# A change to a kernel

A Trainium2 kernel in Tile. Each change is traced through the code before it is run; then its result is given, and at the end why.

## The inputs

From the reference program:

~~~python
D_MODEL = 1024
BATCH = 1
SEQ = 256
DEPTH = 2
D_FF = 2816
EPS = 1e-6
FOURIER_GROUPS = 8
FOURIER_GROUP_DIM = 128
FOURIER_WIDTH = FOURIER_GROUPS * FOURIER_GROUP_DIM
DIL_PAIRS = ((128, 1), (512, 4), (2048, 16))
DIL_HEADS_PER_GROUP = 2
DIL_HEAD_DIM = 64
DIL_HEADS = DIL_HEADS_PER_GROUP * len(DIL_PAIRS)
DIL_WIDTH = DIL_HEADS * DIL_HEAD_DIM
DIL_OUT_WIDTH = DIL_HEADS_PER_GROUP * DIL_HEAD_DIM
DIFF_HEADS = 4
DIFF_HEAD_DIM = 64
DIFF_QK_WIDTH = DIFF_HEADS * 2 * DIFF_HEAD_DIM
DIFF_V_DIM = 2 * DIFF_HEAD_DIM
DIFF_V_WIDTH = DIFF_HEADS * DIFF_V_DIM
SUBLN_EPS = 1e-5
Q_BLOCK = 128
IN_WIDTH = FOURIER_WIDTH + 3 * DIL_WIDTH + 2 * DIFF_QK_WIDTH + DIFF_V_WIDTH
N_BRANCHES = 3
NUM_BUCKETS = 32
MAX_DISTANCE = 1024
N_BIAS_HEADS = DIL_HEADS + DIFF_HEADS
NEG_INF = -1e30
DEPTH_2 = 1
MOBA_HEADS = 8
MOBA_HEAD_DIM = 128
MOBA_WIDTH = MOBA_HEADS * MOBA_HEAD_DIM
MOBA_BLOCK = 256
MOBA_TOPK = 3
MOBA_QCHUNK = 32
ROPE_DIM = MOBA_HEAD_DIM // 4
ROPE_THETA = 500000.0
def setup_inputs(seed=0):
    out = dict(first_inputs(seed))
    for name, value in second_inputs(seed + 1).items():
        if name != "x":
            out[name + "_2"] = value
    return out
def setup_inputs(seed=0):
    import zlib
    import numpy as np
    out = dict(_drawn_inputs(seed))
    spreads = {}
    factors = {}
    for name, (base, spread) in spreads.items():
        noise = np.random.default_rng([zlib.crc32(name.encode()), seed]).standard_normal(out[name].shape)
        drawn = base * np.exp(spread * noise) if base else spread * noise
        out[name] = jnp.asarray(drawn.astype(out[name].dtype))
    for name, factor in factors.items():
        out[name] = (out[name] * factor).astype(out[name].dtype)
    return out
~~~

## The kernel

This version passes the check below. Parts that the changes do not touch are left out, as marked.

~~~python
import math
import numpy as np
import concourse.bacc as bacc
import concourse.bass as bass
import concourse.tile as tile
from concourse import mybir
from concourse.bass_utils import run_bass_kernel_spmd
FT = mybir.dt.float32
FR = mybir.dt.float32r
BF = mybir.dt.bfloat16
I32 = mybir.dt.int32
AF = mybir.ActivationFunctionType
OP = mybir.AluOpType
AX = mybir.AxisListType
PSUM = bass.MemoryType.PSUM
S, D, L = 256, 1024, 2
DFF = 2816
# ... lines 18 to 24 stand in the diff
def first_interleaved(w, blocks):
    return [ks(w, 4 * h, 4 * h + 4, a, b) for h in range(2) for a, b in blocks]
# ... lines 27 to 36 left out
    tiles = [(d, k, 512 * n, 512 * n + 512) for n in range(2) for k in range(22)]
# ... lines 38 to 69 left out
def dense_chunks():
    out = []
    for l in range(L):
        out += ffn_chunks(*(("w_ffn1_" + s, l) for s in ("gate", "up", "down")))
        out += mixer_chunks(l)
        out += ffn_chunks(*(("w_ffn2_" + s, l) for s in ("gate", "up", "down")))
    return out + second_chunks()
def width(chunk):
    return sum(c1 - c0 for _, _, c0, c1 in chunk)
def constants():
# ... lines 80 to 111 left out
    for i, h in enumerate(GLA_LEVELS):
        mid = t // (2 * h) * 2 * h + h
        ex[i] = np.where(t >= mid, (s >= mid) & (s <= t), (s > t) & (s < mid))
        mk[:, i] = (s // (2 * h) == t // (2 * h)) & (s % (2 * h) < h) & (t % (2 * h) >= h)
    ex[7], ex[8] = s > t, s <= t
# ... lines 117 to 123 stand in the diff
def cols(v):
    v = np.asarray(v)
    return np.ascontiguousarray(np.moveaxis(v.reshape(*v.shape[:-1], -1, 128), -1, 0))
def layout(a):
    o = {}
    parts = []
    for ch in dense_chunks():
        rows = [a[w][l][128 * k:128 * k + 128, c0:c1] for (w, l), k, c0, c1 in ch]
        parts.append(np.concatenate(rows, 1).ravel())
# ... lines 133 to 145 stand in the diff
    o["head"] = np.concatenate([np.eye(128, dtype=np.float32), gains.reshape(128, 48)], 1)
    o["g_final"] = np.ascontiguousarray(a["g_final"])
# ... lines 148 to 164 left out
def build(tc, I, out):
    nc = tc.nc
    I = {k[2:]: v for k, v in I.items()}
    V, A, T, G, SP = nc.vector, nc.scalar, nc.tensor, nc.gpsimd, nc.sync
    def pool(name, bufs, **kw):
        return tc.tile_pool(name=name, bufs=bufs, reuse_waits="tile", **kw)
    def bcast_row(ap, n, off=0):
        return bass.AP(tensor=ap.tensor, offset=ap.offset + off, ap=[[0, 128], [1, n]])
    def rep(ap, n, axis):
        dims = [list(d) for d in ap.ap]
        dims.insert(axis, [0, n])
        return bass.AP(tensor=ap.tensor, offset=ap.offset, ap=dims)
    opened = {}
    def enter(name, bufs, **kw):
        p = pool(name, bufs, **kw)
        opened[name] = p
        return p.__enter__()
# ... lines 182 to 187 left out
    ident, gains = head[:, :128], head[:, 128:].rearrange("p (a b) -> p a b", a=6)
# ... lines 189 to 199 left out
    tables = tc.dram_tile([128, 5120], FT, name="tables")
    poswgt = tc.dram_tile([2, 128, 2, NE], FT, name="poswgt")
# ... lines 202 to 219 stand in the diff
                    if parts == 2 and i == 0:
# ... lines 221 to 273 stand in the diff
        if scale is None:
            A.activation(hi, src, AF.Copy)
            V.tensor_tensor(lo, src, hi, OP.subtract)
        else:
            A.activation(hi, src, AF.Copy, scale=scale)
            V.scalar_tensor_tensor(lo, src, scale, hi, op0=OP.mult, op1=OP.subtract)
    def prod(ps, xh, xl, wh, wl, start, stop_):
        T.matmul(ps, lhsT=xh, rhs=wh, start=start, stop=False)
        T.matmul(ps, lhsT=xh, rhs=wl, start=False, stop=False)
        T.matmul(ps, lhsT=xl, rhs=wh, start=False, stop=stop_)
    def mm_tok(ps, X, klist, w, last, mid=None):
        n = len(klist) // 2
        for h in range(2):
            wh, wl = get()
# ... lines 288 to 294 left out
    def wide(p, X, lo=0, hi=8):
        wh, wl = get()
# ... lines 297 to 299 left out
    def rms_power(o, ss, scale, eps):
        V.tensor_scalar(o, ss, scale, eps, op0=OP.mult, op1=OP.add)
        n = o.shape[-1]
        G.tensor_tensor(o, o, mhalf[:, :n], op=OP.pow)
    dense = []
    off = 0
    for ch in dense_chunks():
# ... lines 307 to 320 stand in the diff
    stp = enter("stat", 5)
    xtp = [enter("xt", 1)]
    adp = enter("ada", 2)
    ad1 = enter("ada1", 1)
    psA = enter("psA", 6, space=PSUM)
    psT = enter("psT", 2, space=PSUM)
# ... lines 327 to 335 left out
    def side_steps():
        oh = ad1.tile([32, 512], FT, name="tb_oh", tag="acc")
# ... lines 338 to 351 left out
        G.dma_start(tables, bass.AP(tensor=table.tensor, offset=table.offset, ap=[[0, 128], [1, 5120]]))
        A.activation(c, c, AF.Silu)
        yield
        tiles = {}
        def load(i):
            if i < 96:
                s, k = divmod(i, 8)
                tiles[i] = adp.tile([128, 512], FT, name="ada_w")
                G.dma_start(tiles[i], I["ada"][s // 2, k][:, 512 * (s % 2):512 * (s % 2) + 512])
        load(0)
        load(1)
        for _ in range(3):
# ... lines 364 to 390 left out
        return (xtp[0].tile([128, 8, S], FR, name="xth"), xtp[0].tile([128, 8, S], FR, name="xtl"))
    def turned(src, k, n=2):
# ... lines 393 to 398 left out
    def make_xt(X, src, half, gcol=None, after=None):
# ... lines 400 to 437 left out
    def ffn(norm, following):
        X = norm.X
        with pool("ffn", 1) as fp, pool("ffw", 2) as fw:
# ... lines 441 to 446 left out
            for j in range(6):
# ... lines 448 to 453 left out
                def step(ps, lo, n):
                    mm_tok(ps, X, range(lo, lo + n), w, 7)
# ... lines 456 to 484 left out
            for c in range(22):
# ... lines 486 to 488 left out
                wh, wl = get()
# ... lines 490 to 504 left out
    class Steps:
        def __init__(self, units):
            self.todo, self.live = list(units), []
        def step(self):
            if self.todo:
                self.live.append(self.todo.pop(0))
            for u in list(self.live):
                if next(u, "end") == "end":
                    self.live.remove(u)
            return bool(self.todo or self.live)
# ... lines 515 to 521 stand in the diff
        mp = enter("mx", 1)
        qk = mp.tile([128, 14, S], FT, name="qk")
        bias_t = mp.tile([128, 4096], FT, name="bias", tag="bm")
        bias = bias_t[:, :3840].rearrange("p (a b) -> p a b", a=10)
        G.dma_start(bias, bass.AP(tensor=tables.tensor, offset=tables.offset + 127,
                                  ap=[[5119, 128], [512, 10], [1, 384]]))
        yaT = (mp.tile([128, 8, S], FR, name="yah"), mp.tile([128, 8, S], FR, name="yal"))
        rb = mp.tile([128, S], FT, name="rbc")
        lv = mp.tile([128, 4, 64], FT, name="lam_v")
        G.dma_start(lv, bass.AP(tensor=I["lam"].tensor, offset=I["lam"].offset + 256 * l,
                                ap=[[0, 128], [64, 4], [1, 64]]))
        sg = mp.tile([128, 1], FT, name="subln")
# ... lines 534 to 554 left out
        ps = [[bank("a") for _ in range(2)] for _ in range(2)]
# ... lines 556 to 624 left out
        def dil_unit(s, qt):
# ... lines 626 to 649 left out
            po = bank("dpv")
# ... lines 651 to 656 left out
        def diff_unit(h, qt):
# ... lines 658 to 660 left out
            for m in range(2):
                rows = slice(64 * m, 64 * m + 64)
                T.matmul(p[m][:, :256], lhsT=qk[rows, 6 + h, q], rhs=qk[rows, 10 + h], start=True, stop=True)
            lo = aw.tile([128, 2, 256], FT, name="flog", tag="lo")
# ... lines 665 to 684 left out
            if h == 0:
                yct[qt].append(vp.tile([128, 4, 128], FT, name="fon"))
            rc, ss, on = yct[qt]
            po = bank("fpv")
# ... lines 689 to 701 left out
            for i in range(4):
                T.transpose(pt[:, 128 * i:128 * i + 128], on[:, i], ident)
            split(ycT[0][:, :, q], ycT[1][:, :, q], pt.rearrange("p (a b) -> p a b", a=4), sg)
        def fin_b():
# ... lines 706 to 708 left out
            p = turned(ybn, 0, 1)
# ... lines 710 to 716 stand in the diff
                mm_tok(ps, X, chunk4(h), w, 7)
            for t in range(2):
                A.activation(v[:, t], ps[t][:, :w], AF.Copy, scale=norm.r[:, t:t + 1])
        def gate(j, dst):
            bg = zb.tile([128, 512], FT, name="bg")
            G.dma_start(bg, bcast_row(I["b_gate"], 512, 3072 * l + 512 * j))
            ps = [bank("z") for _ in range(2)]
# ... lines 724 to 751 left out
        for n in range(2):
            ps = [bank("yb") for _ in range(2)]
            wh, wl = get()
# ... lines 755 to 770 left out
        ps = [[bank("o") for _ in range(2)] for _ in range(2)]
# ... lines 772 to 797 left out
            self.xg = p.tile([128, 2, D], FT, name="xg")
# ... lines 799 to 820 left out
    def second_mixer(norm):
        leave("xt")
        p2 = enter("p2", 1)
        xtp[0] = enter("xt", 1)
        MB = enter("moba", 1)
        ra, rr = norm.rest()
        xg, gg, gex, gmask, gwt = norm.xg, norm.gg, norm.gex, norm.gmask, norm.gwt
        A1, B1 = norm.A1, ada["cols"][:, 0]
        xs = MB.tile([128, 2, D], FT, name="xs", tag="kT")
        X = new_xt()
# ... lines 831 to 868 left out
        def turn():
# ... lines 870 to 874 left out
        ps = [[bank("q") for _ in range(2)] for _ in range(2)]
# ... lines 876 to 889 left out
        def moba_unit(h):
# ... lines 891 to 912 left out
            po = bank("mpv")
            hs = slice(128 * h, 128 * h + 128)
# ... lines 915 to 917 left out
            for t in range(2):
                V.tensor_scalar(oa[:, t, hs], po[:, 128 * t:128 * t + 128], f[:, 4 + t:5 + t], None, op0=OP.mult)
        att = Steps([moba_unit(h) for h in range(8)])
        for dst in (kT, mv):
            for n in range(2):
                ps = [bank("kv") for _ in range(2)]
                for h in range(2):
                    mm_tok(ps, X, chunk4(h), 512, 7)
# ... lines 926 to 932 stand in the diff
                    for t in range(2):
                        A.activation(mv[:, t, 512 * n:512 * n + 512], ps[t], AF.Copy)
        turn()
        QK = p2.tile([128, 4, 2, S], FT, name="gqk", tag="r0")
        gv = p2.tile([128, 2, D], FT, name="gv", tag="r1")
        lg = (gg.tile([128, 2, 512], FR, name="lgh"), gg.tile([128, 2, 512], FR, name="lgl"))
        gl = gg.tile([17, S], FT, name="gl")
        V.memset(gl, 1.0)
        for g in range(0, 8, 2):
# ... lines 942 to 945 left out
            A.activation(QK[:, hh:hh + 2, 1 if g < 4 else 0], p.rearrange("p (a b) -> p a b", a=2), AF.Copy,
                         scale=sc if g < 4 else 1.0)
# ... lines 948 to 990 left out
        def gla_unit(h, t):
            tok = slice(128 * t, 128 * t + 128)
            E = gw.tile([128, 8, 128], FT, name="gE")
            for half in range(2):
                p = bank("gex")
                m = gex[:, 0:4] if half == 0 else gex[:, 4 + 4 * t:8 + 4 * t]
                m = m.rearrange("p a b -> p (a b)")
                for i in range(2):
                    T.matmul(p, lhsT=lg[i][:, t, 128 * h:128 * h + 128], rhs=m, start=i == 0, stop=i == 1)
                A.activation(E[:, 4 * half:4 * half + 4].rearrange("p a b -> p (a b)"), p, AF.Exp)
            for i, m in enumerate(GLA_LEVELS):
                q = QK[:, h, :, tok]
                v = bass.AP(tensor=q.tensor, offset=q.offset,
                            ap=[list(q.ap[0]), [2 * m, 64 // m], [S + m, 2], [1, m]])
                e = E[:, i].rearrange("p (b h r) -> p b h r", h=2, r=m)
                V.tensor_tensor(e, v, e, OP.mult)
            V.tensor_tensor(E[:, 7], QK[:, h, t, tok], E[:, 7], OP.mult)
            if t == 0:
                cross[h] = GP.tile([128, 128], FT, name="gcr")
                V.tensor_copy(cross[h], E[:, 7])
            yield
            Sc = gw.tile([128, 2, 128], FT, name="gS")
            p = [bank("gp"), bank("gp")]
            T.matmul(p[0][:, 0:128], lhsT=QK[:, h, 0, tok], rhs=QK[:, h, 1, tok], start=True, stop=True)
            for i in range(7):
                T.matmul(p[(i + 1) // 4][:, 128 * ((i + 1) % 4):128 * ((i + 1) % 4) + 128], lhsT=E[:, i], rhs=E[:, i],
                         start=True, stop=True)
            if t == 1:
                px = tbank()
                T.matmul(px[:, 0:128], lhsT=cross[h], rhs=E[:, 7], start=True, stop=True)
                A.activation(Sc[:, 1], px[:, 0:128], AF.Copy)
            V.tensor_tensor(Sc[:, 0], p[0][:, 0:128], ident, OP.mult)
            for i in range(7):
                V.copy_predicated(Sc[:, 0], gmask[:, i],
                                  p[(i + 1) // 4][:, 128 * ((i + 1) % 4):128 * ((i + 1) % 4) + 128])
            yield
            vs = slice(256 * h, 256 * h + 256)
            po = bank("go")
            T.matmul(po[:, :256], lhsT=Sc[:, 0], rhs=gv[:, t, vs], start=True, stop=t == 0)
            if t == 1:
                T.matmul(po[:, :256], lhsT=Sc[:, 1], rhs=gv[:, 0, vs], start=False, stop=True)
# ... lines 1032 to 1038 stand in the diff
            for h in range(2):
                mm_tok(ps, X, chunk4(h), 512, 7)
            if j < 2:
                for t in range(2):
                    A.activation(gr[:, t, 512 * j:512 * j + 512], ps[t], AF.Copy)
# ... lines 1044 to 1050 left out
        router = Router()
# ... lines 1052 to 1073 left out
        for n in range(2):
            for b, src in enumerate((oaT, obT)):
                ps = [bank("y") for _ in range(2)]
                for h in range(2):
# ... lines 1078 to 1082 left out
                    if n == 1 and b == 0 and h == 1:
                        router.bias()
# ... lines 1085 to 1087 left out
        ps = [[bank("o") for _ in range(2)] for _ in range(2)]
        router.place(z[:, :, D:], ob, m)
# ... lines 1090 to 1096 stand in the diff
                    make_xt(M, m, 1)
                if h == 1:
                    sl = slice(512 * n, 512 * n + 512)
                    for t in range(2):
                        V.tensor_tensor(z[:, t, sl], ps[n][t], router.gA[:, sl], OP.mult)
                        V.tensor_tensor(router.xa[:, t, sl], router.xa[:, t, sl], z[:, t, sl], OP.add)
                    if n:
                        router.turn(1)
                    for t in range(2):
# ... lines 1106 to 1113 stand in the diff
    class Router:
        def __init__(self):
            ep = enter("ep", 1, side="right")
            bp = enter("bp", 1, side="right")
            rt = enter("rt", 1, side="right")
            lt = enter("lt", 1)
            def load(p, name, src, shape):
                t = p.tile(shape, FT, name=name)
                G.dma_start(t, src)
                return t
            self.g1 = load(lt, "gate1", bcast_row(mods, D), [128, D])
            self.A2 = load(lt, "A2", bcast_row(mods, D, 2 * D), [128, D])
            self.n2 = load(lt, "n2", bcast_row(I["norm2"], D), [128, D])
            self.B2 = load(rt, "B2", bcast_row(mods, D, D), [128, D])
            self.wr = load(rt, "wr", I["router"], [128, 8, NE])
            self.br = load(rt, "br", bcast_row(I["b_router"], NE), [128, NE])
            self.b2 = rt.tile([128, 8], FT, name="b2")
            with nc.allow_non_contiguous_dma(reason="one row as columns"):
                G.dma_start(self.b2, bass.AP(tensor=mods.tensor, offset=mods.offset + D, ap=[[1, 128], [128, 8]]))
# ... lines 1133 to 1139 stand in the diff
            self.pos = ep.tile([128, 2, NE], FT, name="pos")
            self.wT = ep.tile([NE, 2, 128], FT, name="wgtT")
            self.most = ep.tile([1, 2], I32, name="most")
# ... lines 1143 to 1147 left out
            self.oh = bp.tile([128, 2, 256], FR, name="oh0")
# ... lines 1149 to 1159 left out
        def place(self, xa, hT, hn):
            self.xa, self.hn = xa, hn
            self.hT = hT.rearrange("p a (b c) -> p (a b) c", c=S)
            V.tensor_tensor(self.gA, self.g1, self.A2, OP.mult)
            for t in range(2):
                V.tensor_tensor(xa[:, t], x[:, t], self.A2, OP.mult)
# ... lines 1166 to 1169 left out
        def turn(self, n):
# ... lines 1171 to 1187 left out
        def choose(self):
            lgt, sel, m8, pos, den, h2, hn = self.lgt, self.sel, self.m8, self.pos, self.den, self.h2, self.hn
# ... lines 1190 to 1217 left out
            V.scalar_tensor_tensor(pos, p[:, :2 * NE].rearrange("p (a b) -> p a b", a=2), 1.0, sel,
                                   op0=OP.add, op1=OP.mult)
            V.tensor_scalar(pos, pos, -1.0, None, op0=OP.add)
            self.places(0, self.oh)
            rest(1)
            p = tbank()
            for t in range(2):
# ... lines 1225 to 1231 stand in the diff
                                rep(self.pos[:, t, 4 * g:4 * g + 4], SL, 2), rep(self.slots, 4, 1), OP.is_equal)
        def weigh(self):
            wgt, den = self.wgt, self.den
            for t in range(2):
                A.activation(wgt[:, t], self.lgt[:, t], AF.Exp, bias=self.nm[:, t:t + 1])
            V.tensor_tensor(wgt, wgt, self.sel, OP.mult)
            V.tensor_reduce(den[:, 0:2], wgt, axis=AX.X, op=OP.add)
            V.reciprocal(den[:, 2:4], den[:, 0:2])
            V.tensor_tensor(wgt, wgt, rep(den[:, 2:4], NE, 2), OP.mult)
# ... lines 1241 to 1247 stand in the diff
        ypp = enter("psY", 1, space=PSUM)
        php = enter("psH", 2, space=PSUM)
        pop = enter("psO", 1, space=PSUM)
        pfp = enter("psF", 1, space=PSUM)
        def hbank(name):
# ... lines 1253 to 1289 stand in the diff
                    for t in range(2):
# ... lines 1291 to 1376 stand in the diff
        fin = []
        ss = sm.tile([128, 4], FT, name="ss")
        def gated_sum(t):
            for n in range(2):
                sl = slice(512 * n, 512 * n + 512)
                tmp = w2.tile([128, 512], FT, name="osb")
                V.tensor_tensor(tmp, y[t][n], fin[0][:, sl], OP.mult)
                V.tensor_tensor(x[:, t, sl], x[:, t, sl], tmp, OP.add)
                squares(n, t)
# ... lines 1386 to 1425 stand in the diff
        leave("psF", "psO", "psH", "psY")
        yp = enter("yout", 1)
# ... lines 1428 to 1434 stand in the diff
                V.tensor_tensor(r, ss[:, t:t + 1], ss[:, 2 + t:3 + t], OP.add)
                rms_power(r, r, 1.0 / D, 1e-5)
                if t:
                    V.tensor_tensor(ys[:, t], x[:, t], fin[1], OP.mult)
                    A.activation(ys[:, t], ys[:, t], AF.Copy, scale=r)
# ... lines 1440 to 1451 left out
    def rest(e, fp, f1, pp, h2, slots, g2):
        one = bass.ds(e, 1)
        def bk(name):
            return pp.tile([128, 512], FT, name=name, tag="r")
        def weights(src):
            w = fp.tile([128, 2048], FT, name="rw")
            SP.dma_start(w, src.rearrange("a p n -> (a p) n"))
            return w
# ... lines 1460 to 1465 left out
        for b in range(1, S // SL):
            ohf = f1.tile([128, 2, SL], FT, name="rohf")
            oh = f1.tile([128, 2, SL], FR, name="roh")
# ... lines 1469 to 1476 left out
            xg = f1.tile([128, 8, SL], FT, name="rxg")
            for k in range(8):
                p = bk("rx")
                for i in range(2):
                    for t in range(2):
                        T.matmul(p[:, :SL], lhsT=h2[i][:, t, 128 * k:128 * k + 128], rhs=oh[:, t],
                                 start=i + t == 0, stop=i + t == 2)
# ... lines 1484 to 1504 stand in the diff
                V.tensor_scalar(v, v, 7.0, None, op0=OP.min)
                sg = f1.tile([128, 4, SL], FT, name="rsg")
                A.activation(sg, v[:, 0:4], AF.Sigmoid, scale=1.702)
# ... lines 1508 to 1522 stand in the diff
                    T.matmul(p, lhsT=wt[:, t], rhs=os_, start=True, stop=True)
                    d = f1.tile([128, 512], FT, name="rd")
                    V.tensor_tensor(d, p, g2[:, sl], OP.mult)
                    V.tensor_tensor(x[:, t, sl], x[:, t, sl], d, OP.add)
    with tc.manual_schedule():
        st.start()
        n = Norm(gains[:, 0])
        side = side_steps()
# ... lines 1531 to 1539 left out
        for _ in side:
# ... lines 1541 to 1546 left out
def kernel(**inputs):
    arrays = layout({k: np.asarray(v) for k, v in inputs.items()})
    nc = bacc.Bacc("TRN2", target_bir_lowering=False, num_devices=1)
    I = {k: nc.dram_tensor(k, v.shape, mybir.dt.from_np(v.dtype), kind="ExternalInput").ap() for k, v in arrays.items()}
# ... lines 1551 to 1555 left out
~~~

## The check

Each version is built for the chip and then run in the instruction-level simulator with its race detector on. The run must end, and the outputs must be finite and agree with the reference within bounds. A version can fail by a data race, a semaphore race, a deadlock, NaN or inf, wrong values, a read of memory that it has not written, or a refusal by the build. The simulator fills memory that was never written with NaN and refuses most reads of bytes that still belong to an earlier tile. Tile gives a tile its slot at its first write; tiles of one tag take their slots in the order in which the code first writes them, while other ready work may be reordered; a deadlock over slots is found when the kernel is built.

## Change 1, to the kernel above

~~~diff
--- before.py
+++ after.py
@@ -18,7 +18,6 @@
 NE, SL = 32, 64
 NEG = -1e30
 RAW, HL = 3, 5
-OUT_ORDER = [*range(4 * NE - 3), 4 * NE - 2, 4 * NE - 3, 4 * NE - 1]
 GLA_LEVELS = [1, 2, 4, 8, 16, 32, 64]
 def ks(w, lo, hi, c0, c1):
     return [(w, k, c0, c1) for k in range(lo, hi)]
@@ -117,7 +116,6 @@
     c["gla_exp"] = np.ascontiguousarray(
         np.concatenate([ex[0:4], ex[4:8], ex[4:7], ex[8:9]]).transpose(1, 0, 2))
     c["gla_mask"] = mk
-    c["fold"] = np.concatenate([np.eye(64, dtype=f)] * 2)
     c["before"] = (s < t).astype(f)
     c["slots"] = np.ascontiguousarray(np.broadcast_to(np.arange(SL, dtype=f), (128, SL)))
     return c
@@ -133,13 +131,12 @@
     o["dense"] = np.concatenate(parts)
     o["ada"] = np.ascontiguousarray(a["w_ada_2"][0].reshape(8, 128, 6, 1024).transpose(2, 0, 1, 3))
     o["exp_in"] = np.ascontiguousarray(
-        a["w_exp_in_2"][0].reshape(NE, 2, 4, 128, 4, 256, 2).transpose(0, 4, 1, 3, 2, 6, 5)
-    ).reshape(NE, 4, 2, 128, 2048)
+        a["w_exp_in_2"][0].reshape(NE, 4, 2, 128, 2, 2, 256, 2).transpose(0, 4, 1, 3, 2, 5, 7, 6)
+    ).reshape(NE, 8, 128, 2048)
     o["exp_out"] = np.ascontiguousarray(
-        a["w_exp_out_2"][0].reshape(NE, 2, 4, 128, 2, 512).transpose(0, 4, 1, 3, 2, 5)
-    ).reshape(NE, 2, 2, 128, 2048)
+        a["w_exp_out_2"][0].reshape(NE, 4, 2, 128, 1024).transpose(0, 1, 3, 2, 4)).reshape(NE, 4, 128, 2048)
     o["exp_bias"] = np.ascontiguousarray(
-        a["b_exp_in_2"][0].reshape(NE, 2, 4, 128, 2).transpose(3, 0, 1, 4, 2)).reshape(128, NE, 16)
+        a["b_exp_in_2"][0].reshape(NE, 2, 2, 2, 128, 2).transpose(4, 0, 1, 5, 3, 2)).reshape(128, NE, 16)
     o["exp_bias_out"] = np.ascontiguousarray(a["b_exp_out_2"][0])
     o["x"] = np.ascontiguousarray(a["x"][0].reshape(2, 128, D).transpose(1, 0, 2))
     gains = cols(np.stack([a[n][l] for l in range(L) for n in ("g_ffn1", "g_mix", "g_ffn2")]))
@@ -202,18 +199,20 @@
     mods = tc.dram_tile([4, D], FT, name="mods")
     class Stream:
         def __init__(self, chunks, raw, hl):
-            self.ch, self.raw, self.hl = chunks, [(raw, "raw")] * RAW, [hl] * HL
+            self.ch, self.raw, self.hl = chunks, [(raw, f"raw{i}") for i in range(RAW)], [(hl, f"c{i}") for i in range(HL)]
+            self.units = [(i, h) for i in range(DENSE) for h in range(2)]
             self.d = self.c = self.u = self.step = 0
             self.R, self.C = {}, {}
-            self.pre, self.post = [], []
-            self.side = self.units = None
-            self.hold = False
+            self.todo = []
+            self.side = self.steps = self.last = None
+            self.T, self.once = {}, set()
+        def place(self):
+            p, tag = self.raw.pop(0)
+            return (p, tag), p.tile([128, 2048], FT, name="raw", tag=tag)
         def load(self, parts=1):
-            if self.d < len(self.ch):
+            while self.raw and self.d < len(self.ch):
                 ap, w = self.ch[self.d]
-                p, tag = self.raw[0]
-                self.raw = self.raw[1:] + self.raw[:1]
-                r = p.tile([128, 2048], FT, name="raw", tag=tag)
+                self.T[self.d], r = self.place()
                 for i in range(parts):
                     sl = slice(w // parts * i, w // parts * (i + 1))
                     SP.dma_start(r[:, sl], ap[:, sl])
@@ -221,53 +220,68 @@
                         load_x(256, 512)
                 self.R[self.d] = r
                 self.d += 1
+                if self.d <= RAW:
+                    break
+        def done(self, i):
+            del self.R[i]
+            p = self.T.pop(i)
+            if p not in self.once:
+                self.raw.append(p)
+                self.load()
+        def more(self, p, tags, once=False):
+            for tag in tags:
+                if once:
+                    self.once.add((p, tag))
+                self.raw.insert(0, (p, tag))
+                self.load()
+        def rows(self, srcs):
+            _, r = self.place()
+            for i, src in enumerate(srcs):
+                SP.dma_start(r[:, 1024 * i:1024 * i + 1024], src)
+            return r[:, :1024], r[:, 1024:]
         def convert(self):
-            i, h = divmod(self.c, 2)
+            i, h = self.units[self.c]
             r, w = self.R[i], self.ch[i][1] // 2
-            p = self.hl[self.c % len(self.hl)]
-            hi = p.tile([128, 1024], FR, name="wh")
-            lo = p.tile([128, 1024], FR, name="wl")
-            A.activation(hi[:, :w], r[:, h * w:h * w + w], AF.Copy)
-            V.tensor_tensor(lo[:, :w], r[:, h * w:h * w + w], hi[:, :w], OP.subtract)
+            p, tag = self.hl.pop(0)
+            self.hl.append((p, tag))
+            both = p.tile([128, 2048], FR, name="w", tag=tag)
+            hi, lo = both[:, :1024], both[:, 1024:]
+            r = r[:, h * w:h * w + w]
+            A.activation(hi[:, :w], r, AF.Copy)
+            V.tensor_tensor(lo[:, :w], r, hi[:, :w], OP.subtract)
             self.C[self.c] = (hi, lo)
             self.c += 1
             if h:
-                del self.R[i]
-                self.load()
-        def more(self, p, tags, once=False):
-            for tag in tags:
-                self.raw.insert(0, (p, tag))
-                self.load()
-                if once:
-                    self.raw.pop()
-        def due(self, q):
-            now = [f for n, f in q if n <= self.step]
-            q[:] = [(n, f) for n, f in q if n > self.step]
+                self.done(i)
+        def due(self):
+            now = [f for n, f in self.todo if n <= self.step]
+            self.todo = [(n, f) for n, f in self.todo if n > self.step]
             for f in now:
                 f()
-        def later(self, q, n, f):
-            q.append((self.step + n, f))
+        def later(self, n, f):
+            self.todo.append((self.step + n, f))
         def start(self):
             self.load(2)
             load_x(512, D)
             for _ in range(RAW - 1):
                 self.load()
-        def fill(self):
-            while self.c < min(self.u + len(self.hl), 2 * len(self.ch)):
+        def get(self):
+            while self.c < min(len(self.units), self.u + HL) and self.units[self.c][0] < self.d:
                 self.convert()
-        def get(self):
-            self.step += 1
-            self.due(self.pre)
-            if not self.hold:
-                self.fill()
-            self.due(self.post)
             if self.u % 2 == 0:
-                if self.units:
-                    self.units.step()
+                if self.steps:
+                    self.steps.step()
             elif self.side:
                 next(self.side, None)
             self.u += 1
             return self.C.pop(self.u - 1)
+        def whole(self):
+            if self.last is not None:
+                self.done(self.last)
+            self.last = DENSE if self.last is None else self.last + 1
+            self.step += 1
+            self.due()
+            return self.R[self.last]
     def get():
         return st.get()
     def split(hi, lo, src, scale=None):
@@ -307,14 +321,14 @@
         w = width(ch)
         dense.append((bass.AP(tensor=I["dense"].tensor, offset=I["dense"].offset + off, ap=[[w, 128], [1, w]]), w))
         off += 128 * w
-    for q in range(4 * NE + 5):
-        if q < 4 * NE:
-            dense += [(I["exp_in"][q // 4, q % 4, h], 2048) for h in range(2)]
-        if q >= 5:
-            e, j = divmod(OUT_ORDER[q - 5], 4)
-            dense.append((I["exp_out"][e, j // 2, j % 2], 2048))
-    raw = enter("raw", RAW)
-    hl = enter("hl", HL)
+    for q in range(2 * NE + 1):
+        if q < 2 * NE:
+            dense += [(I["exp_in"][q // 2, 4 * (q % 2) + m], 2048) for m in range(4)]
+        if q:
+            dense += [(I["exp_out"][(q - 1) // 2, 2 * ((q - 1) % 2) + m], 2048) for m in range(2)]
+    raw = enter("raw", 1)
+    hl = enter("hl", 1)
+    DENSE = len(dense_chunks())
     st = Stream(dense, raw, hl)
     sm = enter("small", 2)
     jk = enter("junk", 1)
@@ -515,7 +529,7 @@
         def finish(self):
             while self.step():
                 pass
-            st.units = None
+            st.steps = None
     def mixer(l, norm, next_gain):
         X = norm.X
         lam_init = 0.8 - 0.6 * math.exp(-0.3 * l)
@@ -710,7 +724,7 @@
             split(ybT[0][:, 0], ybT[1][:, 0], p[:, :S])
         att = Steps([diff_unit(h, qt) for qt in range(2) for h in range(4)] +
                     [dil_unit(s, qt) for qt in range(2) for s in range(2)] + [fin_b()])
-        st.units = att
+        st.steps = att
         for v, w in ((vc, 512), (vb, 384)):
             ps = [bank("v") for _ in range(2)]
             for h in range(2):
@@ -926,7 +940,7 @@
                     if h == 0:
                         turn()
                     if dst is mv and n == 0 and h == 0:
-                        st.units = att
+                        st.steps = att
                 if dst is kT:
                     rotate(ps, kT, n)
                 else:
@@ -1032,7 +1046,7 @@
             A.activation(ob[:, t, vs], po[:, :256], AF.Copy)
             junk = jk.tile([128, 512], BF, name="junk")
             A.activation(junk[:, :256], ob[:, t, vs], AF.Square, accum_out=obs[:, 4 * t + h:4 * t + h + 1])
-        att = st.units = Steps([gla_unit(h, t) for h in range(4) for t in range(2)])
+        att = st.steps = Steps([gla_unit(h, t) for h in range(4) for t in range(2)])
         zb = enter("zb", 2)
         for j in range(6):
             ps = [bank("z") for _ in range(2)]
@@ -1090,7 +1104,6 @@
         st.more(p2, ("r2", "r3", "r0", "r1"))
         for h in range(2):
             for n in range(2):
-                st.hold = h + n == 2
                 mm_tok(ps[n], M, chunk4(h), 512, 7,
                        mid=(lambda: router.turn(0)) if h and n else None)
                 if h == 0 and n == 0:
@@ -1106,8 +1119,9 @@
                         V.tensor_tensor(z[:, t, sl], ps[n][t], router.g1[:, sl], OP.mult)
                         V.tensor_tensor(x[:, t, sl], x[:, t, sl], z[:, t, sl], OP.add)
                     router.squares(n)
-        st.more(xtp[0], ("xth", "xtl"), once=True)
-        st.hold = False
+        st.more(hl, [f"c{i}" for i in range(HL)])
+        st.more(xtp[0], ("xtl",))
+        st.more(xtp[0], ("xth",), once=True)
         router.choose()
         leave("lt", "gla")
         return router
@@ -1133,7 +1147,6 @@
             self.bo = load(bp, "bo", I["exp_bias_out"], [NE, D])
             self.slots = load(ep, "slots", I["slots"], [128, SL])
             self.before = load(ep, "before", I["before"], [128, 128])
-            self.fold = load(ep, "fold", I["fold"], [128, SL])
             self.ebias = load(ep, "ebias", I["exp_bias"], [128, NE, 16])
             self.h2 = (ep.tile([128, 2, D], FR, name="h2h"), ep.tile([128, 2, D], FR, name="h2l"))
             self.wgt = ep.tile([128, 2, NE], FT, name="wgt")
@@ -1225,7 +1238,6 @@
                 T.matmul(p[:, 0:NE], lhsT=ones, rhs=sel[:, t], start=t == 0, stop=t == 1)
             V.tensor_reduce(den[0:1, 0:1], p[0:1, 0:NE], axis=AX.X, op=OP.max)
             V.tensor_copy(self.most[:, 0:1], den[0:1, 0:1])
-            st.fill()
         def places(self, g, oh):
             for t in range(2):
                 V.tensor_tensor(oh[:, t].rearrange("p (a b) -> p a b", a=4),
@@ -1241,7 +1253,7 @@
             G.dma_start(poswgt[0], self.pos)
             G.dma_start(poswgt[1], wgt)
     def moe(router):
-        pos, wgt, h2, slots, fold, ebias = (getattr(router, n) for n in ("pos", "wgt", "h2", "slots", "fold", "ebias"))
+        wgt, h2, slots, ebias = (getattr(router, n) for n in ("wgt", "h2", "slots", "ebias"))
         w2 = enter("ew2", 2)
         actp = enter("act", 3)
         leave("rt", "psT", "psA")
@@ -1253,37 +1265,35 @@
             return php.tile([128, 512], FT, name=name, tag="h")
         y = [[ypp.tile([128, 512], FT, name=f"y{t}{n}") for n in range(2)] for t in range(2)]
         xgp = enter("xg", 1)
-        PRE, POST, later = st.pre, st.post, st.later
+        later = st.later
         class Group:
             def __init__(self, g):
                 self.g = g
                 self.oh = w2.tile([128, 2, 256], FR, name="oh") if g else router.oh
-                p, tags = ((xgp, ("xga", "xgb")), (xtp[0], ("xth", "xtl")))[g % 2]
-                self.x = [p.tile([128, 4, 4, 2, SL], FR, name="xgt", tag=tag) for tag in tags]
+                p, tag = ((xgp, "xg"), (xtp[0], "xth"))[g % 2]
+                self.x = p.tile([128, 8, 4, SL], FT, name="xgt", tag=tag)
                 self.w = w2.tile([128, 4, 2, 128], FT, name="ohw")
-                self.todo = [lambda k=k: later(PRE, 1, self.gather(k)) for k in range(8 if g else 0)] + \
+                self.todo = [lambda k=k: self.gather(k, hbank("gat")) for k in range(0, 8 if g else 0, 2)] + \
                             [lambda e=e: self.weights(e) for e in (0, 2)]
                 if g:
                     router.places(g, self.oh)
-            def gather(self, k, p=None):
-                p = hbank("gat") if p is None else p
-                for i in range(2):
-                    for t in range(2):
-                        T.matmul(p[:, 256 * i:256 * i + 256], lhsT=h2[i][:, t, 128 * k:128 * k + 128],
-                                 rhs=self.oh[:, t], start=t == 0, stop=t == 1)
-                return lambda: A.activation(self.x[k // 4][:, k % 4].rearrange("p e c s -> p c e s"),
-                                            p.rearrange("p (c e s) -> p c e s", c=2, e=4), AF.Copy)
-            def pair(self, k):
-                for f in [self.gather(i, y[i % 4 // 2][i % 2]) for i in (k, k + 1)]:
-                    f()
+            def gather(self, k, p):
+                for b in range(2):
+                    sl = slice(128 * (k + b), 128 * (k + b) + 128)
+                    for i in range(2):
+                        for t in range(2):
+                            T.matmul(p[:, 256 * b:256 * b + 256], lhsT=h2[i][:, t, sl], rhs=self.oh[:, t],
+                                     start=i + t == 0, stop=i + t == 2)
+                A.activation(self.x[:, k:k + 2].rearrange("p k e s -> p (k e s)"), p, AF.Copy)
             def weights(self, e):
                 ds_ = []
                 for t in range(2):
                     d = w2.tile([128, 2, 2, SL], FT, name="wdup")
-                    oh = self.oh[:, t].rearrange("p (a b) -> p a b", a=4)[:, e:e + 2]
-                    wg = rep(wgt[:, t, 4 * self.g + e:4 * self.g + e + 2], SL, 2)
-                    for c in range(2):
-                        G.tensor_tensor(d[:, :, c], oh, wg, OP.mult)
+                    oh = self.oh[:, t].bitcast(FT)
+                    for i in range(2):
+                        n = 4 * self.g + e + i
+                        A.activation(d[:, i], rep(oh[:, SL * (e + i):SL * (e + i + 1)], 2, 1), AF.Copy,
+                                     scale=wgt[:, t, n:n + 1])
                     ds_.append(d)
                 def turn():
                     p = hbank("wts")
@@ -1291,86 +1301,64 @@
                         for i in range(2):
                             T.transpose(p[:, 256 * i + 128 * t:256 * i + 128 * t + 128],
                                         ds_[t][:, i].rearrange("p a b -> p (a b)"), ident)
-                    later(PRE, 1, lambda: A.activation(self.w[:, e:e + 2].rearrange("p a b c -> p (a b c)"), p,
-                                                       AF.Copy))
-                later(POST, 6, turn)
+                    A.activation(self.w[:, e:e + 2].rearrange("p a b c -> p (a b c)"), p, AF.Copy)
+                later(1, turn)
             def step(self):
                 if self.todo:
                     self.todo.pop(0)()
-        def flush():
-            while PRE or POST:
-                st.step += 1
-                st.due(PRE)
-                st.due(POST)
         grp = {0: Group(0)}
-        for k in (0, 2):
-            grp[0].pair(k)
-        act, osb = {}, {}
-        def combine(e, n, t):
-            T.matmul(y[t][n], lhsT=grp[e // 4].w[:, e % 4, t], rhs=osb[e, n], start=e == 0, stop=e == NE - 1)
-        def hidden(e, j):
+        act, osb, pos_ = {}, {}, {}
+        def combine(e):
+            for t in range(2):
+                for n in range(2):
+                    r = slice(64 * n, 64 * n + 64)
+                    T.matmul(y[t][n], lhsT=grp[e // 4].w[r, e % 4, t], rhs=osb[e][r], start=e == 0, stop=e == NE - 1)
+        def both(ps, x, w, c, start, stop_):
+            for n in range(2):
+                T.matmul(ps[64 * n:64 * n + 64], lhsT=x, rhs=w[:, 1024 * c + 512 * n:1024 * c + 512 * n + 512],
+                         start=start, stop=stop_)
+        def hidden(e, a, between):
             X = grp[e // 4].x
             ph = hbank("hid")
-            for h in range(4):
-                wh, wl = get()
-                if e + j == 0 and h in (1, 2):
-                    grp[0].pair(2 * h + 2)
-                for i in range(2):
-                    k = 2 * h + i
-                    lhs = X[k // 4][:, k % 4, e % 4].rearrange("p c s -> p (c s)")
-                    T.matmul(ph, lhsT=lhs, rhs=wh[:, 512 * i:512 * i + 512], start=k == 0, stop=False)
-                    T.matmul(ph, lhsT=lhs, rhs=wl[:, 512 * i:512 * i + 512], start=False, stop=k == 7)
+            for m in range(4):
+                if e + a == 0 and m < 3:
+                    grp[0].gather(2 * m + 2, y[(m + 1) // 2][(m + 1) % 2])
+                w = st.whole()
+                for c in range(2):
+                    both(ph, X[:, 2 * m + c, e % 4], w, c, m + c == 0, m + c == 4)
+                between()
             hs = w2.tile([128, 512], FT, name="hs")
-            later(PRE, 1, lambda: A.activation(hs, ph, AF.Copy))
-            later(POST, 3 if e < NE - 1 or j < 3 else 2, lambda: folded(e, j, hs))
-        pfs = {}
-        def folded(e, j, hs):
-            if j % 2 == 0:
-                pfs[0] = pfp.tile([128, 8, SL], FT, name="pf")
-            pf = pfs[0]
+            A.activation(hs, ph, AF.Copy)
+            later(2, lambda: activate(e, a, hs))
+        def activate(e, a, hs):
+            pf = pfp.tile([128, 8, SL], FT, name="pf")
             for c in range(4):
-                T.matmul(pf[:, 4 * (c // 2) + 2 * (j % 2) + c % 2], lhsT=hs[:, 128 * c:128 * c + 128], rhs=fold,
-                         start=True, stop=True)
-            if j % 2 == 0:
-                return
-            hf = j // 2
+                T.transpose(pf[:, 2 * c:2 * c + 2].rearrange("p a b -> p (a b)"), hs[:, 128 * c:128 * c + 128], ident)
             v = w2.tile([128, 8, SL], FT, name="v")
-            V.tensor_tensor(v, pf, rep(ebias[:, e, 8 * hf:8 * hf + 8], SL, 2), OP.add)
+            V.tensor_tensor(v, pf, rep(ebias[:, e, 8 * a:8 * a + 8], SL, 2), OP.add)
             V.tensor_scalar(v[:, 0:4], v[:, 0:4], 7.0, None, op0=OP.min)
+            sg = w2.tile([128, 4, SL], FT, name="sg")
+            A.activation(sg, v[:, 0:4], AF.Sigmoid, scale=1.702)
             V.tensor_scalar(v[:, 4:8], v[:, 4:8], 7.0, -7.0, op0=OP.min, op1=OP.max)
             V.scalar_tensor_tensor(v[:, 4:8], v[:, 4:8], 1.0, v[:, 0:4], op0=OP.add, op1=OP.mult)
-            sg = w2.tile([128, 4, SL], FT, name="sg")
-            hi, lo = (act[e][:, 4 * hf:4 * hf + 4, i] for i in range(2))
-            d = 3 if e < NE - 1 or j < 3 else 2
-            later(PRE, d, lambda: A.activation(sg, v[:, 0:4], AF.Sigmoid, scale=1.702))
-            later(POST, d, lambda: V.tensor_tensor(v[:, 4:8], v[:, 4:8], sg, OP.mult))
-            later(PRE, 2 * d, lambda: A.activation(hi, v[:, 4:8], AF.Copy))
-            later(POST, 2 * d, lambda: V.tensor_tensor(lo, v[:, 4:8], hi, OP.subtract))
-        pos_ = {}
-        def outputs(e, j):
-            n, kh = divmod(j, 2)
-            if kh == 0:
-                pos_[n] = pop.tile([128, 512], FT, name="po") if e < NE - 1 or n == 0 else hbank("po")
-            po = pos_[n]
-            for h in range(2):
-                wh, wl = get()
-                for i in range(2):
-                    k = 4 * kh + 2 * h + i
-                    lhs = act[e][:, k].rearrange("p c s -> p (c s)")
-                    T.matmul(po, lhsT=lhs, rhs=wh[:, 512 * i:512 * i + 512], start=k == 0, stop=False)
-                    T.matmul(po, lhsT=lhs, rhs=wl[:, 512 * i:512 * i + 512], start=False, stop=k == 7)
-            if kh:
-                osb[e, n] = w2.tile([128, 512], FT, name="osb")
+            V.tensor_tensor(act[e][:, 4 * a:4 * a + 4], v[:, 4:8], sg, OP.mult)
+        def outputs(e, m):
+            if m == 0:
+                pos_[0] = pop.tile([128, 512], FT, name="po")
+            po = pos_[0]
+            w = st.whole()
+            for c in range(2):
+                both(po, act[e][:, 4 * (m // 2) + 2 * c + m % 2], w, c, m + c == 0, m + c == 4)
+            if m == 3:
+                osb[e] = w2.tile([128, 512], FT, name="osb")
+                A.activation(osb[e], po, AF.Copy)
                 if e < NE - 1:
-                    later(PRE, 1, lambda: A.activation(osb[e, n], po, AF.Copy))
-                    later(POST, 3, lambda: [combine(e, n, t) for t in range(2)])
-                else:
-                    A.activation(osb[e, n], po, AF.Copy)
+                    later(2, lambda: combine(e))
         def bias_part():
             p = hbank("wT")
             for t in range(2):
                 T.transpose(p[:NE, 128 * t:128 * t + 128], wgt[:, t], ident)
-            later(PRE, 1, lambda: A.activation(router.wT.rearrange("p a b -> p (a b)"), p[:NE, :256], AF.Copy))
+            A.activation(router.wT.rearrange("p a b -> p (a b)"), p[:NE, :256], AF.Copy)
         def bias_sum(t):
             for n in range(2):
                 T.matmul(y[t][n], lhsT=router.wT[:, t], rhs=router.bo[:, 512 * n:512 * n + 512], start=False, stop=False)
@@ -1386,40 +1374,41 @@
         def squares(n, t):
             junk = jk.tile([128, 512], BF, name="junk")
             A.activation(junk, x[:, t, 512 * n:512 * n + 512], AF.Square, accum_out=ss[:, 2 * n + t:2 * n + t + 1])
-        for q in range(4 * NE + 5):
-            e, j = divmod(q, 4)
+        grp[0].gather(0, y[0][0])
+        for q in range(2 * NE + 1):
+            e, a = divmod(q, 2)
+            g = e // 4 + 1
             if q == 1:
                 router.weigh()
-            if q == 17:
-                later(POST, 1, bias_part)
-            if q in (20, 22):
-                later(POST, 1, lambda: bias_sum(q // 2 - 10))
-            if q == 12:
+            if q == 6:
                 count = nc.values_load(router.most[:, 0:1], min_val=0, max_val=S,
                                        skip_runtime_bounds_check_because="a count of at most S tokens")
-            if q == 26:
+            if q == 9:
+                later(1, bias_part)
+            if q in (10, 11):
+                later(1, lambda: bias_sum(q - 10))
+            if q == 13:
                 leave("bp")
-                fp = enter("fin", 1, side="right")
-                for src in (bcast_row(mods, D, 3 * D), bcast_row(I["final_norm"], D)):
-                    fin.append(fp.tile([128, D], FT, name=f"fin{len(fin)}"))
-                    G.dma_start(fin[-1], src)
+            if q == 2 * NE:
+                fin.extend(st.rows((bcast_row(mods, D, 3 * D), bcast_row(I["final_norm"], D))))
+            def between():
+                if q in (2, 3):
+                    grp[0].step()
+                if e % 4 >= 1 and g < NE // 4:
+                    grp[g].step()
             if e < NE:
-                if j == 0:
-                    act[e] = actp.tile([128, 8, 2, SL], FR, name="act")
-                hidden(e, j)
-            if q >= 5:
-                outputs(*divmod(OUT_ORDER[q - 5], 4))
-            if q in (2, 3):
-                grp[0].step()
-            g = e // 4 + 1
-            if e % 4 >= 1 and g < NE // 4:
-                grp[g].step()
-            elif e % 4 == 0 and j == 3 and g < NE // 4:
-                grp[g] = Group(g)
-        flush()
-        for t in range(2):
-            for n in range(2):
-                combine(NE - 1, n, t)
+                if e % 4 == 1 and a == 0 and g < NE // 4:
+                    grp[g] = Group(g)
+                if a == 0:
+                    act[e] = actp.tile([128, 8, SL], FT, name="act")
+                hidden(e, a, between)
+            if q:
+                for m in range(2):
+                    outputs((q - 1) // 2, 2 * ((q - 1) % 2) + m)
+        while st.todo:
+            st.step += 1
+            st.due()
+        combine(NE - 1)
         for t in range(2):
             gated_sum(t)
         leave("xg", "act", "ew2", "xt", "p2")
@@ -1428,7 +1417,7 @@
         ys = yp.tile([128, 2, D], FT, name="ys")
         fp = enter("rest", 2)
         f1 = enter("rest1", 1)
-        pp = enter("psR", 2, space=PSUM)
+        pp = enter("psR", 4, space=PSUM)
         def final():
             for t in range(2):
                 r = sm.tile([128, 1], FT, name="rfin")
@@ -1484,21 +1473,19 @@
                 V.tensor_copy(xg[:, k], p[:, :SL])
             ac = f1.tile([128, 8, SL], FT, name="rac")
             hs = f1.tile([SL, 2, 512], FT, name="rhs")
-            for j in range(4):
-                p = bk("rh")
-                for h in range(2):
-                    w = weights(I["exp_in"][one, j, h])
+            for hf in range(2):
+                ps = [bk("rh") for _ in range(2)]
+                for m in range(4):
+                    w = weights(I["exp_in"][one, 4 * hf + m])
                     for i in range(4):
-                        k = 4 * h + i
-                        T.matmul(p[:SL, :], lhsT=xg[:, k], rhs=w[:, 512 * i:512 * i + 512], start=k == 0, stop=k == 7)
-                V.tensor_copy(hs[:, j % 2], p[:SL, :])
-                if j % 2 == 0:
-                    continue
-                hf = j // 2
+                        k = 2 * m + i // 2
+                        T.matmul(ps[i % 2][:SL, :], lhsT=xg[:, k], rhs=w[:, 512 * i:512 * i + 512], start=k == 0, stop=k == 7)
+                for jj in range(2):
+                    V.tensor_copy(hs[:, jj], ps[jj][:SL, :])
                 pf = bk("rf")
                 for jj in range(2):
                     for c in range(4):
-                        o = 4 * (c // 2) + 2 * jj + c % 2
+                        o = 2 * c + jj
                         T.transpose(pf[:, SL * o:SL * o + SL], hs[:, jj, 128 * c:128 * c + 128], ident[:SL, :SL])
                 v = f1.tile([128, 8, SL], FT, name="rv")
                 V.tensor_tensor(v, pf.rearrange("p (a b) -> p a b", a=8), rep(eb[:, 8 * hf:8 * hf + 8], SL, 2), OP.add)
@@ -1508,15 +1495,15 @@
                 V.tensor_scalar(v[:, 4:8], v[:, 4:8], -7.0, 1.0, op0=OP.max, op1=OP.add)
                 V.tensor_tensor(v[:, 4:8], v[:, 4:8], v[:, 0:4], OP.mult)
                 V.tensor_tensor(ac[:, 4 * hf:4 * hf + 4], v[:, 4:8], sg, OP.mult)
+            ps = [bk("ro") for _ in range(2)]
+            for m in range(4):
+                w = weights(I["exp_out"][one, m])
+                for i in range(4):
+                    T.matmul(ps[i % 2][:SL, :], lhsT=ac[:, 4 * (m // 2) + 2 * (i // 2) + m % 2],
+                             rhs=w[:, 512 * i:512 * i + 512], start=m + i // 2 == 0, stop=m + i // 2 == 4)
             for n in range(2):
-                p = bk("ro")
-                for h in range(2):
-                    w = weights(I["exp_out"][one, n, h])
-                    for i in range(4):
-                        k = 4 * h + i
-                        T.matmul(p[:SL, :], lhsT=ac[:, k], rhs=w[:, 512 * i:512 * i + 512], start=k == 0, stop=k == 7)
                 os_ = f1.tile([SL, 512], FT, name="ros")
-                V.tensor_copy(os_, p[:SL, :])
+                V.tensor_copy(os_, ps[n][:SL, :])
                 sl = slice(512 * n, 512 * n + 512)
                 for t in range(2):
                     p = bk("rc")
~~~

### Trace

1. Hunks in order.
- Constants: `OUT_ORDER` and `fold` go.
- `layout`: `exp_in` becomes [NE,8,128,2048] and `exp_out` [NE,4,128,2048]; `exp_bias` is permuted.
- `Stream`: tags `raw0..2` and `c0..4`, with `bufs` 1. `raw` becomes a free list. New: `whole`, `done`, `rows`. `wh` and `wl` share one FR tile.
- Chunk list: 4 in-chunks, then 2 out-chunks, per q.
- `st.units` becomes `st.steps`; `hold` and `fill` go.
- `more` lends `c0..4`, `xtl` and `xth` (once) to the raw stream.
- `Group`: `x` is FT, `gather` accumulates four matmuls, `wdup` moves to ScalarE with `oh.bitcast(FT)`.
- `hidden`, `outputs`, `combine`: fp32 matmuls on 64-partition halves. `activate` uses transposes.
- `fin` is loaded through `st.rows`.
- `psR` grows to 4; `rest` follows the new layouts.

2. Dense stream. `start` loads chunk 0 and breaks (`d <= RAW`), then loads chunks 1 and 2; the free list is then empty. `convert` of half 1 of chunk i calls `done(i)`, which returns the tag and loads chunk i+3. `self.hl` rotates c0..c4 with `c < u + HL`. At get u, unit u+4 takes the tag of unit u-1, whose matmuls were traced before this call if each caller finishes with its weights first. The callers are partly left out; the printed ones do one get and then use it. Five tags of one slot give the depth of five slots. A half chunk is at most 1024 wide and fits.

3. Lending. `st.more(p2, r2,r3,r0,r1)` loads four chunks, and those tags now recirculate through `done`. The last dense gets come before `st.more(hl, ...)`, so every reader of a `c` tile is traced by then. A raw tile is 2048×4 = 8192 B, the same as `both`, so the tags do not grow. `xth` and `xtl` are 8×256×4 = 8192 B. Places: 3+4+5+1+1 = 14.

4. Does `xth` clash between the raw stream and odd groups? At that point 7 expert chunks (offsets 0–6) hold the raw and r tags. `c0..4` take 7–11, `xtl` takes 12 and `xth` takes 13. Offsets 0–3 belong to q=0, 4–9 to q=1, 10–15 to q=2, so chunk 13 is read in `hidden` at q=2. `Group(1)` is made at e=1, a=0, which is q=2, and `between` traces its gather after m=0, while chunk 13 is read at m=3. The slot comes at first write, so the ScalarE copy into `xgt` must wait for the readers of chunk 13, which are traced later.

5. Is that wait a cycle? Inside `tc.manual_schedule()` the trace order matters.
- TensorE at q=2: m0 matmuls, gather(0) matmuls into an `hbank`, m1, gather(2), m2, gather(4), m3.
- `psH` has 2 slots of tag "h". `ph` holds one through the copy after m3, and gather(0) takes the other.
- Group 0's `weights(0)` steps at m=0 and its `turn` fires in the `whole` of m=1, asking for a third `hbank("wts")`.
- That tile needs the slot of `ph`, freed only after m3 and the `hs` copy, or the slot of gather(0), freed by the copy into `xgt`.
- The copy into `xgt` needs `xth`, freed only after the m3 matmuls on chunk 13.
- Tiles of one tag are first written in code order, but other ready work may be reordered. The m1–m3 matmuls write `ph`, which already has its slot, and read `grp[0].x`, so their data does not depend on the blocked tiles.

6. Check of the offset, since step 5 rests on it. `load` now loops `while self.raw`, and every `done` of a place not in `once` reloads at once. After the last dense `done`, all 7 places hold expert chunks, `d = DENSE+7`. The `xth` chunk is DENSE+13. `whole` returns DENSE at its first call. q=0 uses 4 calls and q=1 uses 4+2, so q=2 starts at offset 10 and m=3 reads 13. The first copy into `xgt` is traced after m=0, three chunks before the release. The count stands.

7. Which order do the engines keep? The Trainium skill ("PSUM — Partial Sum Buffer") states that ScalarE's queue is strict FIFO and that matmuls start and complete in program order. If `manual_schedule` emits in trace order, ScalarE holds at the `xgt` copy. TensorE then reaches `T.transpose(p...)` of `turn` at m=1, which needs an "h" slot, and neither slot can free: `ph` needs m1–m3, which sit behind the transpose. Even without `turn`, gather(2) after m=1 needs an "h" slot in the same way. If the scheduler may hoist m1–m3 past them, chunk 13 is released and the chain unwinds: the `hs` copy would also be free to pass. The emission rule of `manual_schedule` is not printed. In the passing code `Group(1)` was made at q=3, when 8+8+8 conversions and more had passed, and the two `once` chunks lay near offsets 7–8 of a converted stream. The wait on a later-traced reader is therefore new.

8. Layouts. `exp_in` axes are (e, m, c, p, a, b, f, g) with row 256m+128c+p, and chunk (a,m) has columns (c, b, g, f). `both` sends block b to partitions 64b, and k = 2m+c matches `X[:, 2*m+c]`. Transpose c' of `hs` gives `pf` index 2c'+b with c' = 2g+fh, so indices 0:4 are g=0 and 4:8 are g=1, each ordered (fh, b). The bias axes (a, b, fh, p, g) are permuted to (a, g, fh, b), which agrees. `act` index 4a+2fh+b holds features 512a+256b+128fh. `exp_out` chunk m, part c holds rows 256m+128c, so m = 2a+b and c = fh; `4*(m//2)+2*c+m%2` is that index.

9. PSUM bits. The two halves of `ph` and `po` lie in different quadrants, each with its own `start`. In `gather`, b=1 starts after b=0 has finished accumulating, and only bits are cleared. `combine` writes four different `y` banks; n=0 and n=1 are different row tiles into different banks. `start=e == 0` overwrites the gather scratch in `y`. `combine(0)` fires in q=3, before `bias_sum` at q=10 and 11. The lambda fires within the same q.

10. Remaining reads. `weigh` at q=1 writes `wgt` before `weights` at q=2. `activate(e,1)` fires two `whole` calls after `hidden`, which is at `outputs(e,1)`; m=0 and 1 read act 0–3, and act 4–7 are first read in the next q. Group 0's `w[:, 0:2]` is written at q=2, before `combine(0)`. `rows` at q=64 pops a free tag, since no chunks remain to load. Whether an FT read of the FR tile `oh` and fp32 matmuls into partition 64 pass the builder is not settled by the printed lines. `psR` needs 4 banks after the other four pools are left.

11. Weighing. Layouts, accumulation flags and first reads close. The open fault is `xth`: `Group(1).x` is first written in trace order before the last reader of the raw chunk in the same single slot, and the two "h" slots close the cycle when engines follow trace order, as a manual schedule suggests. The build should report this as a deadlock over slots. A pass needs the scheduler to hoist m1–m3, and a refusal over operands ranks lower.

Verdict before the run: it deadlocks (chance of passing: 27 in 100).

### Result

The version deadlocked.

~~~text
DeadlockException: Deadlock detected!
Tile wts_13024 (needed by I-13025, InstMatmult from kernel.py::1302) is waiting for a slot of tag 'h' of pool 'psH' (bufs=2); all of that tag's slots are held by gat_13012, hid_12999.
Tile xgt_12994 (needed by I-13021, InstActivation from kernel.py::1287) is waiting for a slot of tag 'xth' of pool 'xt' (bufs=1); all of that tag's slots are held by raw_12787.
Tile raw_13050 (needed by I-13051, InstDMACopy from kernel.py::218) is waiting for a slot of tag 'c4' of pool 'hl' (bufs=1); all of that tag's slots are held by raw_12783.
If the tiles on a line above must be live at the same time, raise bufs= for their tag or give some of them another tag.
  line 1539, in kernel: with tile.TileContext(nc) as tc:
~~~

## Trying a fix

Steps 4 to 6 found this fault. In the message raw_12787 is chunk 13, which holds tag 'xth'; the copy into xgt_12994 waits for it, and wts_13024 finds both 'h' slots held by gat_13012 and hid_12999. The once-only place must carry a chunk read before q=2.

~~~diff
--- before.py
+++ after.py
@@ -1120,7 +1120,7 @@
                         V.tensor_tensor(x[:, t, sl], x[:, t, sl], z[:, t, sl], OP.add)
                     router.squares(n)
+        st.more(xtp[0], ("xth",), once=True)
         st.more(hl, [f"c{i}" for i in range(HL)])
         st.more(xtp[0], ("xtl",))
-        st.more(xtp[0], ("xth",), once=True)
         router.choose()
         leave("lt", "gla")
~~~

Lent first, xth takes chunk 7, read at m=3 of q=1, before Group(1) copies into it. The c tiles take 8 to 12 and xtl 13; there are still 14 places, then 13, and no byte is added. The place that rows pops keeps its position in the rotation, and likely is a raw tag that outlives p2 and xt. What remains is a fault hidden behind the deadlock, such as a refusal over the FT view of oh, or values out of bounds. Chance of passing: 80 in 100.

The patched version passed the check.

The run confirms that lending `xth` first cures the fault in the check; the patched version was not run on a chip. It gives up loads into `c0..c4` ahead of the one into `xth`. "The once-only place must carry a chunk read before q=2" is too strict: chunk 10, read at m=0 of q=2, is also traced before the first `gather`, and `Group(1)` could be made later instead.

## Why change 1 failed

The rule comes from the code and the message: a tile takes its slot at its first write and waits for the holder's readers. Matmuls start in program order (the Trainium skill, "PSUM — Partial Sum Buffer"), and the deadlock shows that inside `tc.manual_schedule()` the build did not move the matmuls of m=1 to 3 ahead of the blocked transposes.

The first kernel shared `xth` too, but its lent chunks were converted by the sixteenth expert `get`, before `Group(1)` existed.

On a chip. The build stops while the instructions are being ordered, so no program exists and nothing reaches a chip.

The trace in hindsight. Steps 4 to 7 decided it. Step 7 rested on a guess about the unprinted emission rule of `manual_schedule`; the message supports it, since the reader of `c4` was not hoisted past `turn`.

Step 7 miscounts the first kernel. "8+8+8 conversions and more": `Group(1)` came after 16 expert gets, so 20 halves were converted. "near offsets 7–8": with `hold`, chunk 0 was already converted and 1–7 loaded, so the lent chunks were 8 and 9.

Step 2 rested on partly unprinted callers. The patched version keeps `oh.bitcast(FT)`, the matmuls into partition 64 and the layouts, which settles the doubts of step 10 for the build and the simulator.

To carry over. When a change alters the pace of a weight stream that borrows a one-slot tag from another buffer, count which chunk lands in that tag and check that its last reader is issued before the other tile's first write. If it is not, follow which other slots the blocked write keeps held, and whether those readers queue behind the work that waits for them.
